# A change to a kernel

A Trainium2 kernel in Tile. Each change is traced through the code before it is run; then its result is given, and at the end why.

## The inputs

From the reference program:

~~~python
D_MODEL = 1024
BATCH = 1
SEQ = 256
DEPTH = 1
GRID_W = 64
CTX_LEN = 256
N_HEADS_M = 4
HEAD_DIM_M = 128
W_M = N_HEADS_M * HEAD_DIM_M
N_HEADS_H = 4
HEAD_DIM_H = 128
W_H = N_HEADS_H * HEAD_DIM_H
CONV_K = 3
CHUNK_M = 64
CHUNK_H = 32
N_EXPERTS = 32
TOP_K = 4
D_EXPERT = D_MODEL
SWIGLU_LIMIT = 7.0
SWIGLU_ALPHA = 1.702
MOE_BLOCK = 256
EPS = 1e-6
SPLIT_SIZES = (2 * W_M, W_M, W_M, W_H, W_H, W_H, 2 * W_H, D_MODEL, D_MODEL, 4 * N_HEADS_M)
SPLIT_POINTS = tuple(np.cumsum(SPLIT_SIZES)[:-1].tolist())
N_IN = int(sum(SPLIT_SIZES))
kernel_name = 'hybrid_mlstm_hgrn2_moe_dit'
_drawn_inputs = setup_inputs
def setup_inputs(seed: int = 0) -> dict:
    key = jax.random.key(seed)
    ks = jax.random.split(key, 32)
    nrm = jax.random.normal
    D, F, E, H = D_MODEL, D_EXPERT, N_EXPERTS, N_HEADS_M
    i_bias = 0.1 * nrm(ks[10], (DEPTH, 2, H))
    f_bias = 3.0 + 3.0 * jax.random.uniform(ks[11], (DEPTH, 2, H))
    b_in = jnp.concatenate([0.02 * nrm(ks[12], (DEPTH, N_IN - 4 * H)),
                            jnp.concatenate([i_bias, f_bias], axis=1).reshape(DEPTH, 4 * H)], axis=-1)
    return {
        'x': nrm(ks[0], (BATCH, SEQ, D)),
        'c': nrm(ks[1], (BATCH, D)),
        'ctx': nrm(ks[2], (BATCH, CTX_LEN, D)),
        'c_ctx': nrm(ks[3], (D,)),
        'w_ada': 0.5 * D ** -0.5 * nrm(ks[4], (DEPTH, D, 6 * D)),
        'b_ada': 0.02 * nrm(ks[5], (DEPTH, 6 * D)),
        'norm_mix_pre': 1.0 + 0.05 * nrm(ks[6], (DEPTH, D)),
        'norm_mix_post': 1.0 + 0.05 * nrm(ks[7], (DEPTH, D)),
        'norm_ffn_pre': 1.0 + 0.05 * nrm(ks[8], (DEPTH, D)),
        'norm_ffn_post': 1.0 + 0.05 * nrm(ks[9], (DEPTH, D)),
        'w_in': D ** -0.5 * nrm(ks[13], (DEPTH, D, N_IN)),
        'b_in': b_in,
        'conv_w': (CONV_K * CONV_K) ** -0.5 * nrm(ks[14], (DEPTH, CONV_K, CONV_K, 2 * W_M)),
        'lb_raw': 0.1 * nrm(ks[15], (DEPTH + 1, 2, W_H)),
        'm_norm': 1.0 + 0.05 * nrm(ks[16], (DEPTH, W_M)),
        'h_norm': 1.0 + 0.05 * nrm(ks[17], (DEPTH, W_H)),
        'w_pa': W_M ** -0.5 * nrm(ks[18], (DEPTH, W_M, D)),
        'w_pb': W_H ** -0.5 * nrm(ks[19], (DEPTH, W_H, D)),
        'w_out': D ** -0.5 * nrm(ks[20], (DEPTH, D, D)),
        'w_router': D ** -0.5 * nrm(ks[21], (DEPTH, D, E)),
        'b_router': 0.01 * nrm(ks[22], (DEPTH, E)),
        'w_gu': D ** -0.5 * nrm(ks[23], (DEPTH, E, D, 2 * F)),
        'b_gu': 0.02 * nrm(ks[24], (DEPTH, E, 2 * F)),
        'w_dn': F ** -0.5 * nrm(ks[25], (DEPTH, E, F, D)),
        'b_dn': 0.02 * nrm(ks[26], (DEPTH, E, D)),
    }
def setup_inputs(seed=0):
    import zlib
    import numpy as np
    out = dict(_drawn_inputs(seed))
    spreads = {}
    factors = {'norm_ffn_post': 3.786, 'lb_raw': 8.0, 'b_router': 4.083, 'b_gu': 8.0, 'b_dn': 8.0}
    for name, (base, spread) in spreads.items():
        noise = np.random.default_rng([zlib.crc32(name.encode()), seed]).standard_normal(out[name].shape)
        drawn = base * np.exp(spread * noise) if base else spread * noise
        out[name] = __import__('jax').numpy.asarray(drawn.astype(out[name].dtype))
    for name, factor in factors.items():
        out[name] = (out[name] * factor).astype(out[name].dtype)
    return out
~~~

## The kernel

This version passes the check below. Parts that the changes do not touch are left out, as marked.

~~~python
from contextlib import ExitStack
import concourse.bass as bass
import concourse.tile as tile
from concourse import mybir
from concourse._compat import with_exitstack
F32 = mybir.dt.float32
F32R = mybir.dt.float32r
BF = mybir.dt.bfloat16
I32 = mybir.dt.int32
U32 = mybir.dt.uint32
AF = mybir.ActivationFunctionType
OP = mybir.AluOpType
AX = mybir.AxisListType
PSUM = bass.MemoryType.PSUM
P = 128
D = 1024
KB = 8
T = 256
# ... lines 19 to 27 left out
MQ, MK, MV, MO = 0, 512, 1024, 1536
HQ, HI, HG, HF = 2048, 2560, 3072, 3584
GA, GB, MG = 4608, 5632, 6656
C_ID, C_TRI, C_IOT, C_ROW, C_CM = 0, 128, 256, 320, 352
C_LM = C_CM + 256
NCONST = C_LM + NTERM * 32
def _constants():
    import numpy as np
    c = np.zeros((P, NCONST), np.float32)
    p = np.arange(P)
    c[:, C_ID:C_ID + P] = np.eye(P)
    c[:, C_CM:C_CM + P] = np.where(p[:, None] <= p[None, :], 0.0, NEG)
    c[:, C_CM + P:C_CM + 2 * P] = np.where(p[:, None] >= p[None, :], 0.0, NEG)
    s = (p % 32)[:, None]
    t = np.arange(32)[None, :]
    term = 0
    for b in LEVELS[2:]:
        same = s // (2 * b) == t // (2 * b)
        c[:, C_LM + 32 * term:][:, :32] = same & (s % (2 * b) < b) & (t % (2 * b) >= b)
        c[:, C_LM + 32 * (term + 1):][:, :32] = same & (s % (2 * b) >= b) & (t % (2 * b) < b)
        term += 2
    c[:, C_LM + 32 * term:][:, :32] = s == t
    c[:, C_TRI:C_TRI + P] = p[:, None] < p[None, :]
    c[:, C_IOT:C_IOT + 64] = np.arange(64)[None, :]
# ... lines 52 to 63 stand in the diff
        if dbg is not None and name in dbg:
            nc.gpsimd.dma_start(dbg[name], ap)
    def pool(name, space=None, stack=ctx):
        kw = {} if space is None else {"space": space}
        return stack.enter_context(tc.tile_pool(name=name, bufs=1, reuse_waits="tile", **kw))
    def bcast_rows(vec, n):
        return bass.AP(tensor=vec.tensor, offset=vec.offset, ap=[[0, P], [1, n]])
    cp = pool("cp")
    keep = pool("keep")
    ident = cp.tile([P, P], F32, name="ident")
    tri = cp.tile([P, P], BF, name="tri")
    onb = cp.tile([P, P], BF, name="onb")
    idb = cp.tile([P, P], BF, name="idb")
    iot = cp.tile([P, CAP], F32, name="iot")
    ecol = cp.tile([P, E], F32, name="ecol")
    wr_sb = cp.tile([P, KB, E], F32, name="wr_sb")
    s2c = cp.tile([P, KB], F32, name="s2c")
    a2c = cp.tile([P, KB], F32, name="a2c")
    br_sb = cp.tile([P, E], F32, name="br_sb")
    eps = cp.tile([P, 1], F32, name="eps")
    bgu = cp.tile([P, 512], F32, name="bgu")
    yss = cp.tile([P, 16], F32, name="yss")
    nwt = [cp.tile([P, w], F32, name=f"nwt{i}") for i, w in enumerate((1,) * 12 + (16,) * 2 + (2,) * 4)]
    one1 = cp.tile([P, 1], F32, name="one1")
    nc.vector.memset(one1, 1.0)
# ... lines 89 to 95 stand in the diff
    hmh = keep.tile([P, 4 * 512], F32, name="hmh")
    h_m, h_h = (hmh[:, i * D:(i + 1) * D].rearrange("p (c f) -> p c f", c=2) for i in range(2))
    xs = hmh.rearrange("p (k t) -> p k t", k=KB)
    pst = ExitStack()
    px = pool("px", PSUM)
    psm = pst.enter_context(tc.tile_pool(name="psm", bufs=1, space=PSUM, side="right", reuse_waits="tile"))
    pmm_ = ExitStack()
    pmm = pool("pmm", PSUM, pmm_)
    front = ExitStack()
    ada_sb = ctx.enter_context(tc.tile_pool(name="fa", bufs=1, side="right", reuse_waits="tile")).tile(
        [P, 2, 512], F32, name="ada_sb")
    rpool = lambda name, stack: stack.enter_context(tc.tile_pool(name=name, bufs=1, side="right", reuse_waits="tile"))
# ... lines 108 to 114 stand in the diff
    fp = pool("fp", stack=fps)
    qT = fp.tile([P, HM, T], F32, name="qT")
    kT = fp.tile([P, HM, NTOK], F32, name="kT")
    img = [fp.tile([P, 6, 66], F32, name=f"img{i}") for i in range(2)]
    cim = fp.tile([P, 258], F32, name="cim")
    msk = fp.tile([P, NCONST - C_CM], F32, name="msk")
    cmask = msk[:, 0:256].rearrange("p (d t) -> p d t", d=2)
    lmask = msk[:, 256:].rearrange("p (n t) -> p n t", t=32)
    mgb = fp.tile([P, 2], F32, name="mgb")
    wmg = fp.tile([P, KB, 16], F32, name="wmg")
    bvi = fp.tile([P, 2, 512], F32, name="bvi")
    shc = fp.tile([P, 2, KB], F32, name="shc")
    scc = fp.tile([P, 2, KB], F32, name="scc")
    lb = fp.tile([P, 8], F32, name="lb")
    olb = fp.tile([P, 8], F32, name="olb")
# ... lines 130 to 144 stand in the diff
        t = sp.tile([P, KB, 512], F32, name="aw", tag="aw", bufs=2)
        for h in range(2):
# ... lines 147 to 158 stand in the diff
    nc.gpsimd.memset(cim, 0.0)
    def ada_load(c0, k):
        w = raw_tile()
        nc.sync.dma_start(w, w_ada[k * P:(k + 1) * P, c0:c0 + 2048])
        return w
    def ada_mm(bank, w, k):
        for j in range(4):
            nc.tensor.matmul(bank[32 * j:32 * j + 32, :], cs[:, k, :], w[:, 512 * j:512 * j + 512],
                             start=(k == 0), stop=(k == KB - 1), skip_group_check=True)
# ... lines 168 to 175 stand in the diff
        return load
    n_split = [0]
    def split_tiles():
        n_split[0] += 1
        return [(ring0, ring1)[n_split[0] % 2].tile([P, 2048], F32R, name="wp", tag=t) for t in ("wh", "wl")]
    def split(w, eng):
        hi, lo = split_tiles()
        nc.scalar.copy(hi, w)
        eng.tensor_tensor(lo, w, hi.bitcast(F32), op=OP.subtract)
        return hi, lo
    def mm3(o, ls, rs, late):
        n = len(ls)
# ... lines 188 to 216 stand in the diff
        nc.scalar.activation(lb, lb, AF.Sigmoid)
    def rstd_begin(dst, src, n):
        w = dst.shape[-1]
        a, t = (nwt.pop()[:, 0:w] for _ in range(2))
        nc.vector.tensor_scalar(a, src, -0.5 / n, -0.5 * EPS, op0=OP.mult, op1=OP.add)
        nc.scalar.activation(dst, src, AF.Ln, bias=eps, scale=1.0 / n)
        ex = nc.scalar.activation(dst, dst, AF.Exp, scale=-0.5)
        def finish():
            nc.vector.tensor_mul(t, dst, dst)
            nc.vector.tensor_mul(t, t, a)
            nc.vector.scalar_tensor_tensor(dst, t, 1.5, dst, op0=OP.add, op1=OP.mult)
            return ex
        return finish
# ... lines 230 to 233 left out
    def after(instructions):
        stack = ExitStack()
# ... lines 236 to 250 left out
    def tokens_T(toks):
        for i in range(2):
            for g in range(2):
                tp = psm.tile([P, 4, P], F32, name="tp", tag="A", bufs=2)
                for k in range(4):
                    tps.append(nc.tensor.transpose(tp[:, k], toks[:, i, (4 * g + k) * P:(4 * g + k + 1) * P], ident))
                dst = xs[:, 4 * g:4 * g + 4, i * P:(i + 1) * P]
                if g == 0:
                    nc.vector.tensor_copy(dst, tp)
                else:
                    nc.scalar.copy(dst, tp)
    def modulate(r, ks=range(KB)):
        for k in ks:
            sl = slice(r * T, (r + 1) * T)
            nc.vector.tensor_scalar(xh[:, k, sl], xs[:, k], scc[:, r, k:k + 1], shc[:, r, k:k + 1], op0=OP.mult,
                                    op1=OP.add)
            nc.scalar.activation(xs[:, k], xs[:, k], AF.Identity, scale=scc[:, r, k:k + 1], bias=shc[:, r, k:k + 1])
            nc.vector.tensor_sub(xl[:, k, sl], xs[:, k], xh[:, k, sl].bitcast(F32))
    def win(c0):
# ... lines 270 to 282 stand in the diff
            for j in range(4):
                nc.tensor.matmul(bank[32 * j:32 * j + 32, :], cs[:, 2 * j + s, :], ada_w[i][:, 2 * j + s],
                                 start=(s == 0), stop=(s == 1), skip_group_check=True)
        nc.vector.tensor_copy(mrow, bank)
    def ada_b(i):
        mt = psm.tile([P, 4, P], F32, name="mt", tag="tr", bufs=1)
        for s in range(4):
            nc.tensor.transpose(mt[:, s], mrow[:, s * P:(s + 1) * P], ident)
        nc.vector.tensor_reduce(msum, mt.rearrange("p s (j r) -> p s r j", r=32)[:, :, 0:2], AX.X, OP.add)
        two = slice(2 * i, 2 * i + 2)
        col = lambda c0: cols[:, c0 + 2 * i:c0 + 2 * i + 2][:, None, :].to_broadcast([P, 2, 2])
        rs_ = lambda h: msum[:, 2 * h:2 * h + 2].rearrange("p s r -> p r s")
        nc.vector.tensor_add(shc[:, :, two], rs_(0), col(B_ADA))
        nc.vector.tensor_add(scc[:, :, two], rs_(1), col(B_ADA + 8))
        nc.vector.scalar_tensor_tensor(scc[:, :, two], scc[:, :, two], 1.0, col(N_PRE), op0=OP.add, op1=OP.mult)
        modulate(0, (2 * i, 2 * i + 1))
    def first_mm(u, i):
        for k in (2 * i, 2 * i + 1):
# ... lines 301 to 336 stand in the diff
            first_mm(u, 3)
        in_order.pop()
    bi = lambda col: cols[:, B_IN + col // P:B_IN + col // P + 1]
    work = []
    sig = []
    hexp = []
    estack = []
    def step(n=1):
        for _ in range(n):
            while work:
                try:
                    next(work[0])
                    break
                except StopIteration:
                    work.pop(0)
    def blocks_T(n, *evac, late=0):
        def run(hi, lo):
            h3, l3 = (a.rearrange("p (k f) -> p k f", k=KB) for a in (hi, lo))
            for j, ev in enumerate(evac):
                def blk(j=j, ev=ev):
                    b = mm_bank()
                    cs_ = slice(j * P, (j + 1) * P)
                    mm3(b[:, 0:n], [(h3[:, k, cs_], l3[:, k, cs_]) for k in range(KB)],
                        [(xh[:, k, 0:n], xl[:, k, 0:n]) for k in range(KB)], late)
# ... lines 361 to 363 left out
    def blocks_N(ev):
        def run(hi, lo):
            h3, l3 = (a.rearrange("p (k f) -> p k f", k=KB) for a in (hi, lo))
            for i in range(2):
                def blk(i=i):
                    b = mm_bank()
                    for c2 in range(2):
                        ts_ = slice((2 * i + c2) * P, (2 * i + c2 + 1) * P)
                        mm3(b[:, c2 * 256:(c2 + 1) * 256], [(xh[:, k, ts_], xl[:, k, ts_]) for k in range(KB)],
# ... lines 373 to 376 left out
    hg1 = ExitStack()
    hg2 = ExitStack()
    st.close()
    vps = ExitStack()
# ... lines 381 to 399 left out
    def ev_hq(j):
        def ev(b):
            sg = hq_.tile([P, T], F32, name="sg", tag="sg", bufs=2)
            with after([cex]):
                sig.append(nc.scalar.activation(sg, b[:, 0:T], AF.Sigmoid, bias=bi(HQ + j * P)))
            nc.vector.scalar_tensor_tensor(hqT[:, j], b[:, 0:T], bi(HQ + j * P), sg, op0=OP.add, op1=OP.mult)
        return ev
    def ev_hf(r):
        def ev(b):
            if r % 4 < 2:
                sig.append(nc.scalar.activation(lf[r], b, AF.Sigmoid, bias=bi(HF + r * P)))
                sig.append(nc.scalar.activation(kk[r], b, AF.Sigmoid, bias=nb[:, r:r + 1], scale=-1.0))
# ... lines 412 to 419 left out
    def log_f(r):
        nc.scalar.activation(lf[r], lf[r], AF.Ln, scale=olb[:, r:r + 1], bias=lb[:, r:r + 1])
        nc.vector.tensor_scalar(kk[r], kk[r], olb[:, r:r + 1], None, op0=OP.mult)
    def last_heads():
        sg2 = []
        with after(hexp):
            for r in (2, 6, 3, 7):
                sg2.append(nc.scalar.activation(kk[r], lf[r], AF.Sigmoid, scale=-1.0))
                sg2.append(nc.scalar.activation(lf[r], lf[r], AF.Sigmoid))
        estack.append(exp_table(sg2))
# ... lines 430 to 432 left out
    def hgrn_head(h):
        q = hqT[:, h]
        rl = (h, 4 + h)
        A = hq_.tile([P, 2, T], F32, name="A", tag="A_", bufs=1)
        nc.vector.tensor_tensor_scan(A[:, 0], scm[0], lf[rl[0]][:, 0:T], 0.0, OP.mult, OP.add)
        nc.vector.tensor_tensor_scan(A[:, 1, ::-1], scm[1][:, ::-1], lf[rl[1]][:, 0:T][:, ::-1], 0.0, OP.mult, OP.add)
# ... lines 439 to 442 left out
        nc.vector.tensor_tensor_scan(G[:, 0, 0:T - 1][:, ::-1], one, lf[rl[0]][:, T + 1:NTOK][:, ::-1], 0.0, OP.mult, OP.add)
        nc.vector.tensor_tensor_scan(G[:, 1, 1:T], one, lf[rl[1]][:, T:NTOK - 1], 0.0, OP.mult, OP.add)
        hexp.append(nc.scalar.activation(G, G, AF.Exp))
# ... lines 446 to 451 left out
        nc.gpsimd.tensor_tensor(ks, kk[rl[0]][:, 0:T], kk[rl[1]][:, 0:T], op=OP.add)
        yield
        for d in range(2):
            qh, kh = (1, 0) if d == 0 else (0, 1)
            for li, B in enumerate(LEVELS):
# ... lines 457 to 463 left out
            hexp.append(nc.scalar.activation(X[:, d], X[:, d], AF.Exp))
# ... lines 465 to 467 left out
            hexp.append(nc.scalar.activation(Y[:, d, 0:2], A[:, d].rearrange("p (c t) -> p c t", c=2), AF.Exp))
            hexp.append(nc.scalar.activation(Y[:, d, 2], A[:, d, last * P:(last + 1) * P], AF.Exp, bias=end))
            hexp.append(nc.scalar.activation(Y[:, d, 3], A[:, d, first * P:(first + 1) * P], AF.Exp, scale=-1.0, bias=end))
# ... lines 471 to 474 left out
        for d in range(2):
            qh, kh = (1, 0) if d == 0 else (0, 1)
            kc = kk[rl[d]][:, 0:T]
            for li, B in enumerate(LEVELS):
# ... lines 479 to 484 left out
        tr = psm.tile([P, 2, 2, P], F32, name="trh", tag="tr", bufs=1)
        for d in range(2):
            for ch in range(2):
                nc.tensor.transpose(tr[:, d, ch], G[:, d, ch * P:(ch + 1) * P], ident)
        kt = hq_.tile([P, 2, 2, P], F32, name="kt", tag="kt", bufs=1)
        nc.scalar.activation(kt, tr, AF.Identity)
        hs = slice(h * P, (h + 1) * P)
        yield
        so = psm.tile([P, 2, P], F32, name="so", tag="O", bufs=1)
# ... lines 494 to 513 left out
        for ch in range(2):
            db = psm.tile([P, NTERM, 32], F32, name="db", tag="A", bufs=2)
# ... lines 516 to 526 left out
            nc.vector.tensor_reduce(ds_, dm.rearrange("p n t -> p t n"), AX.X, OP.add)
# ... lines 528 to 531 left out
        for ch in range(2):
            o = psm.tile([P, P], F32, name="ho_", tag="O", bufs=1)
# ... lines 534 to 538 left out
    def ev_conv(blk, with_ctx):
        wcol = lambda t: cols2[:, CONV + 8 * t + blk:CONV + 8 * t + blk + 1]
        def ev(b):
# ... lines 542 to 546 left out
            for t in range(9):
# ... lines 548 to 550 left out
                else:
                    nc.vector.scalar_tensor_tensor(y3, src, wcol(t), y3, op0=OP.mult, op1=OP.add)
            if with_ctx:
                nc.scalar.activation(cim[:, 1:257], b[:, T:NTOK], AF.Identity, bias=bi(blk * P))
                for t in range(3):
# ... lines 556 to 558 left out
                    else:
                        nc.vector.scalar_tensor_tensor(y[:, T:NTOK], src, wcol(3 + t), y[:, T:NTOK], op0=OP.mult,
                                                       op1=OP.add)
# ... lines 562 to 564 left out
    def mlstm_pool():
        hg1.close()
        M["stack"] = ExitStack()
# ... lines 568 to 572 left out
    def gates():
        mp, gi, gf, ga_, gb_, cone, gcol = (M[n] for n in ("mp", "gi", "gf", "ga", "gb", "one", "gcol"))
        for t_ in (gi, gf, gb_):
            nc.gpsimd.memset(t_, 0.0)
# ... lines 577 to 586 left out
        mm3(b, [(wz[:, k], wzl[:, k]) for k in range(KB)], [(xh[:, k], xl[:, k]) for k in range(KB)], 0)
        swap = lambda a: a.rearrange("p (h t) -> p h t", h=2)[:, ::-1, :]
        halves = lambda a: a.rearrange("p (h t) -> p h t", h=2)
        for dst, base, col in ((gi, 0, 0), (gf, 64, 1)):
            nc.scalar.activation(halves(dst[0:4]), swap(b[base:base + 4, :]), AF.Identity)
            nc.scalar.activation(dst[32:36], b[base + 32:base + 36, :], AF.Identity)
            nc.vector.tensor_scalar(dst, dst, mgb[0:R36, col:col + 1], None, op0=OP.add)
        nc.vector.scalar_tensor_tensor(ga_, gf, -1.0, gf, op0=OP.mult, op1=OP.min)
        nc.scalar.activation(ga_, ga_, AF.Exp)
        nc.scalar.activation(ga_, ga_, AF.Ln, bias=1.0)
        yield
        nc.vector.scalar_tensor_tensor(gf, gf, 0.0, ga_, op0=OP.min, op1=OP.subtract)
        nc.vector.tensor_tensor_scan(gb_[0:4], cone[0:4], gf[0:4], 0.0, OP.mult, OP.add)
        nc.vector.tensor_tensor_scan(gb_[32:36, ::-1], cone[32:36], gf[32:36, ::-1], 0.0, OP.mult, OP.add)
# ... lines 601 to 604 left out
        nc.vector.scalar_tensor_tensor(gb_, gb_, -1.0, ga_, op0=OP.mult, op1=OP.subtract)
        nc.vector.tensor_scalar(ga_, ga_, -1.0, None, op0=OP.mult)
        yield
        tg = psm.tile([P, 8, R36], F32, name="tg", tag="tr", bufs=1)
        for i, src in enumerate((gi, gb_)):
            for ch in range(4):
                nc.tensor.transpose(tg[:, 4 * i + ch], src[:, ch * P:(ch + 1) * P], ident[0:R36, 0:R36])
        nc.scalar.activation(gcol[:, 0:4], tg[:, 0:4], AF.Identity)
        nc.scalar.activation(gcol[:, 4:8], tg[:, 4:8], AF.Exp)
    def silu_qk():
        sg = hq_.tile([P, 2, NTOK], F32, name="csg", tag="Y")
        n_ = 0
        for h in range(HM):
            for a, n, sc in ((qT[:, h], T, float(P) ** -0.5), (kT[:, h], NTOK, None)):
                g = sg[:, n_ % 2, 0:n]
                n_ += 1
                sig.append(nc.scalar.activation(g, a, AF.Sigmoid))
                if sc is None:
# ... lines 623 to 638 left out
    def mlstm_head(h):
        mp, ga_ = M["mp"], M["ga"]
        sA = psm.tile([P, 2, T], F32, name="sA", tag="A", bufs=2)
        sB = psm.tile([P, 2, T], F32, name="sB", tag="A", bufs=2)
# ... lines 643 to 646 left out
        mb = psm.tile([P, 2, T], F32, name="mb", tag="tr", bufs=1)
        for d in range(2):
            lat = slice(T, NTOK) if d == 0 else slice(0, T)
            r = 32 * d + h
            nc.tensor.matmul(mb[:, d], ident[0:R36, r:r + 1].to_broadcast([R36, P]), ga_[:, lat], start=True, stop=True)
# ... lines 652 to 654 left out
        for d in range(2):
            nc.vector.tensor_tensor(nx[:, d, 0:3:2], nm[:, d].rearrange("p (c t) -> p c t", c=2),
                                    cmask[:, d:d + 1].to_broadcast([P, 2, P]), op=OP.add)
# ... lines 658 to 660 left out
        for d in range(2):
            wt = mp.tile([P, 7, P], F32, name="wt", tag=f"wt{d}", bufs=1)
            for ch in range(2):
                exps.append(nc.scalar.activation(wt[:, 2 * ch:2 * ch + 2], nm[:, d].rearrange("p (c t) -> p c t", c=2),
                                                 AF.Exp, bias=g_col(d, 0, True, ch, h)))
            lo, hi = ((4, 6), (6, 7)) if d == 0 else ((4, 5), (5, 7))
            for ch, (a, z) in enumerate((lo, hi)):
                exps.append(nc.scalar.activation(wt[:, a:z], nx[:, d, a - 4:z - 4], AF.Exp, bias=g_col(d, 0, False, ch, h)))
# ... lines 669 to 676 left out
            W.append(wt)
        yield
        for tch in range(2):
            o = psm.tile([P, 2, P + 1], F32, name="mo_", tag="O", bufs=1)
            for d in range(2):
# ... lines 682 to 687 left out
                for n, (blk, vch) in enumerate(terms):
# ... lines 689 to 695 left out
            nc.vector.reciprocal(dn2, dn2)
            dst = h_m[:, tch, h * P:(h + 1) * P]
            nc.vector.tensor_scalar(dst, o[:, 0, 0:P], dn2[:, 0:1], None, op0=OP.mult)
            nc.vector.scalar_tensor_tensor(dst, o[:, 1, 0:P], dn2[:, 1:2], dst, op0=OP.mult, op1=OP.add)
            yield
    exps = []
    L = {}
    def late_pool():
        hg2.close()
        L["stack"] = ExitStack()
# ... lines 706 to 711 left out
        L["hj"] = ada_sb[:, 0]
    def ada_rest():
        for i in range(8):
            nc.gpsimd.dma_start(ada_sb[32 * (i % 4):32 * (i % 4) + 1, i // 4, :],
                                b_ada[2048 + 512 * i:2560 + 512 * i].rearrange("(a b) -> a b", a=1))
        for hf in range(2):
# ... lines 718 to 721 left out
            nc.vector.tensor_add(ada_sb[:, hf], ada_sb[:, hf], b)
    def router_columns():
        t = psm.tile([P, 4, P], F32, name="s2t", tag="tr", bufs=1)
        ji = lambda a: a.rearrange("p (j i) -> p j i", j=2)
        for hf, rows_, dst in ((0, slice(64, 128, 32), s2c), (1, slice(0, 64, 32), a2c)):
            for i in range(4):
                nc.tensor.transpose(t[:, i], ada_sb[:, hf, i * P:(i + 1) * P], ident)
            nc.vector.tensor_copy(ji(dst), t[:, :, rows_].rearrange("p i j -> p j i"))
        nc.vector.scalar_tensor_tensor(a2c, a2c, 1.0, cols[:, N_FFN:N_FFN + KB], op0=OP.add, op1=OP.mult)
        b = psm.tile([P, E], F32, name="sbp", tag="tr", bufs=1)
# ... lines 732 to 735 left out
    def ada_rows():
        router_columns()
        dr = tc.dram_tile([8, 512], F32, name="dr")
        for hf in range(2):
            nc.sync.dma_start(dr[4 * hf:4 * hf + 4, :], ada_sb[0:P:32, hf])
        for i, dst, vec in ((0, L["g1n"], n_mix_post[0]), (3, g2n, n_ffn_post[0])):
# ... lines 742 to 750 left out
    def unit(load, run, before=None, after_=None):
        units.append((load, run, before, after_))
# ... lines 753 to 755 left out
    mq_ = [None if cc == 0 else (win(MQ + 256 * cc), blocks_T(T, ev_conv(2 * cc, False), ev_conv(1 + 2 * cc, False))) for cc in range(2)]
    mk_ = [(win(MK + 256 * cc), blocks_T(NTOK, ev_conv(4 + 2 * cc, True), ev_conv(5 + 2 * cc, True))) for cc in range(2)]
    hf_ = [(win(HF + 128 * r), blocks_T(NTOK, ev_hf(r), ev_hf(r + 1))) for r in (0, 4, 2, 6)]
    hi_ = [(win(HI + 256 * cc), blocks_N(ev_hi(cc))) for cc in range(2)]
    mv_ = [(win(MV + 256 * cc), blocks_N(ev_v(cc))) for cc in range(2)]
    def to_hgrn():
        silu_qk()
        estack.append(exp_table(sig))
# ... lines 764 to 770 left out
    def to_mlstm():
        step(100)
        mlstm_pool()
        work.append(gates())
# ... lines 775 to 789 left out
    def head_norms():
# ... lines 791 to 801 left out
        with after(exps[-8:] + [ex]):
            sg3.append(nc.scalar.activation(gmo, gmo, AF.Sigmoid))
            for j in range(HM):
                sg = hj[:, (j % 2) * T:(j % 2) * T + T]
                sg3.append(nc.scalar.activation(sg, ghg[:, j], AF.Sigmoid))
                nc.gpsimd.tensor_tensor(ghg[:, j], ghg[:, j], sg, op=OP.mult)
            for j in range(2):
                sg3.append(nc.scalar.activation(gga[:, 4 * j:4 * j + 4], gga[:, 4 * j:4 * j + 4], AF.Sigmoid))
        for i, (src, gate, nrm) in enumerate(((h_m, gmo, MN), (h_h, ghg, HN))):
            for h in range(HM):
                tr = psm.tile([P, 2, P], F32, name="tra", tag="A", bufs=2)
                for ch in range(2):
                    sl = src[:, ch, h * P:(h + 1) * P]
                    nc.vector.tensor_scalar(sl, sl, hss[:, 8 * i + 4 * ch + h:8 * i + 4 * ch + h + 1], None, op0=OP.mult)
                    nc.tensor.transpose(tr[:, ch], sl, ident)
                nc.vector.scalar_tensor_tensor(gate[:, h], tr.rearrange("p c t -> p (c t)"),
                                               cols2[:, nrm + h:nrm + h + 1], gate[:, h], op0=OP.mult, op1=OP.mult)
                hi, lo = L["aT"][:, 0, i], L["aT"][:, 1, i]
                nc.scalar.copy(hi[:, h], gate[:, h])
                nc.vector.tensor_sub(lo[:, h], gate[:, h], hi[:, h].bitcast(F32))
    sg3 = []
    first = True
    for c0, n, cnt_ in ((HG, "hg", 2), (MO, "mo", 2), (GA, "ga", 4), (GB, "gb", 4)):
        for cc in range(cnt_):
            unit(win(c0 + 256 * cc), blocks_T(T, ev_gate(n, c0, 2 * cc), ev_gate(n, c0, 2 * cc + 1)),
                 to_late if first else head_norms if (n, cc) == ("gb", 2) else None)
            first = False
    def prep(u):
        w = u[0]()
        return split(w, nc.gpsimd if n_split[0] % 3 == 2 and n_split[0] < 25 else nc.vector)
    cur = prep(units[0])
    ctmp = xr[:, 0:3 * D].rearrange("p (c d) -> p c d", c=3)
    nc.sync.dma_start(ctmp[:, 0:2], ctxt.rearrange("(t p) d -> p t d", p=P))
    cex = normalised(ctmp[:, 0:2], 1, ctmp[:, 2])
    def small_loads():
        nc.sync.dma_start(msk, consts[:, C_CM:NCONST])
# ... lines 838 to 846 stand in the diff
        nc.vector.tensor_copy(idb, tmp[:, C_ID:C_ID + P])
        nc.vector.tensor_copy(iot, tmp[:, C_IOT:C_IOT + CAP])
        nc.vector.tensor_copy(ecol, tmp[:, C_ROW:C_ROW + E])
        nc.sync.dma_start(wr_sb, w_router.rearrange("(k p) e -> p k e", p=P))
        nc.sync.dma_start(br_sb, bcast_rows(b_router, E))
        nc.sync.dma_start(bgu, b_gu.rearrange("e (j f) -> (e j) f", f=512))
    first_ev = [ev_hq(j) for j in range(4)] + [ev_conv(0, False), ev_conv(1, False)]
    for i in (4, 5, 0, 1, 2, 3):
        first_ev[i](fb[i // 2][:, (i % 2) * T:(i % 2 + 1) * T])
    ctx_tokens()
    for i, u in enumerate(units):
        if u[2]:
            u[2]()
# ... lines 860 to 880 left out
    moe = ExitStack()
# ... lines 882 to 892 left out
    def load_gu(e, i, fill=True):
        t = chunk().rearrange("p (k f) -> p k f", k=2)
        part = lambda j, n=1: nc.sync.dma_start(t[:, j:j + n], w_gu[e, (2 * i + j) * P:(2 * i + j + n) * P, :]
# ... lines 896 to 899 left out
    def load_dn(e, i, n=4):
        t = chunk().rearrange("p (k f) -> p k f", k=4)
        for j in range(0, 4, n):
            nc.sync.dma_start(t[:, j:j + n], w_dn[e, (4 * i + j) * P:(4 * i + j + n) * P, :]
                              .rearrange("(k p) f -> p k f", p=P))
        return t
    merges = [half(w_pa, 0, HM, 0, 512), half(w_pb, 0, HM, 0, 512), half(w_pa, 0, HM, 512, 512),
              half(w_pb, 0, HM, 512, 512)]
    mraw = [merges[0]()]
    gu_first = [load_gu(0, i) for i in range(2)]
    mraw.append(merges[1]())
    t, load_c2 = load_gu(0, 2, False)
    gu_first.append(t)
    load_c2(0)
    wout = [half(w_out, 0, KB, 256 * i, 256) for i in range(4)]
# ... lines 915 to 919 left out
    yh, yl = (xl.rearrange("p k t -> p (k t)")[:, i * 2 * D:(i + 1) * 2 * D].rearrange("p (k t) -> p k t", t=T)
              for i in range(2))
    wo = [None] * 4
    def split_out(q_, hl_, eng, w):
        nc.scalar.copy(hl_[0], w)
        eng.tensor_tensor(hl_[1], w, hl_[0].bitcast(F32), op=OP.subtract)
        wo[q_] = [a.rearrange("p (k f) -> p k f", k=KB) for a in hl_]
# ... lines 927 to 929 left out
    gu_first.append(t)
    def parts_of(blks):
        for blk in blks:
            nc.scalar.copy(yh[:, blk], gga[:, blk])
        for blk in blks:
            low_part(blk)
    for n_ in range(4):
# ... lines 937 to 941 left out
        if n_ == 0:
            for j in range(2):
                nc.scalar.activation(ggb[:, 4 * j:4 * j + 4], ggb[:, 4 * j:4 * j + 4], AF.Sigmoid)
# ... lines 945 to 947 left out
        elif n_ == 2:
# ... lines 949 to 952 left out
            for q_o, t in ((2, L["moh"].rearrange("p a k t -> p (a k t)")), (3, hmh)):
                nc.sync.dma_start(t.rearrange("p (k f) -> p k f", k=KB),
                                  w_out[:, 256 * q_o:256 * q_o + 256].rearrange("(k p) f -> p k f", p=P))
# ... lines 956 to 959 left out
        for j2, blk in enumerate(blks):
            b = mm_bank()
            for j in range(2):
                cs_ = slice((2 * j2 + j) * P, (2 * j2 + j + 1) * P)
                mm3(b[:, j * T:(j + 1) * T], [(wh_[:, k, cs_], wl_[:, k, cs_]) for k in range(HM)],
# ... lines 965 to 978 left out
    trT = ada_sb[:, 1, 0:2 * P]
    hb1 = ada_sb.rearrange("p a b -> p (a b)").bitcast(BF).rearrange("p (c d) -> p c d", c=2)
    lsum = ada_sb[:, 1, 256:320].rearrange("p (c e) -> p c e", c=2)
    toks_ = [slice(ch * P, (ch + 1) * P) for ch in range(2)]
    banks_ = {}
    def terms(ch, q_, part, ks):
        b = banks_.setdefault((ch, q_ // 2), None)
        if b is None:
# ... lines 987 to 1001 left out
    def residual(ch, hf):
        hs_, r1 = halves_[hf], yss[:, ch:ch + 1]
        nc.vector.scalar_tensor_tensor(x1[:, ch, hs_], ybuf[:, ch, hs_], r1, x1[:, ch, hs_], op0=OP.mult, op1=OP.add)
# ... lines 1005 to 1035 left out
    trT = ada_sb[:, 1, 0:2 * P]
    lsum = ada_sb[:, 1, 256:320].rearrange("p (c e) -> p c e", c=2)
# ... lines 1038 to 1050 left out
    def turned(ch, g):
        tr = psm.tile([P, 4, P], F32, name="trr", tag="A", bufs=2)
        for k in range(4):
            nc.tensor.transpose(tr[:, k], x1[:, ch, (4 * g + k) * P:(4 * g + k + 1) * P], ident)
        return tr
    def logits(ch):
        lT = psm.tile([P, P], F32, name="lT", tag="O", bufs=1)
# ... lines 1058 to 1062 left out
    def logits_back(ch, lT):
        l_sb = trT[:, ch * P:(ch + 1) * P]
        nc.scalar.copy(l_sb, lT)
        lgs[ch] = psm.tile([P, 4, E], F32, name="lgs", tag="tr", bufs=1)
        nc.tensor.transpose(lgs[ch].rearrange("p k e -> p (k e)"), l_sb, ident)
    def select(ch):
        nc.vector.tensor_reduce(lsum[:, ch], lgs[ch].rearrange("p k e -> p e k"), AX.X, OP.add)
        nc.vector.scalar_tensor_tensor(lg[:, ch], lsum[:, ch], yss[:, 2 + ch:3 + ch], br_sb, op0=OP.mult, op1=OP.add)
# ... lines 1071 to 1075 left out
        with nc.allow_low_precision("sums of at most one 1"):
            nc.vector.tensor_reduce(mbf[:, ch], eq[:, ch].rearrange("p j e -> p e j"), AX.X, OP.add)
    def biases(e, n=CAP):
# ... lines 1079 to 1082 left out
        for u in range(2):
            for g in range(G):
                j, c0 = divmod(D * u + W * g, 512)
                nc.tensor.matmul(banks[u][n * g:n * g + n, :], ident[:, 4 * e + j:4 * e + j + 1].to_broadcast([P, n]),
                                 bgu[:, c0:c0 + W], start=True, stop=False, skip_group_check=True)
        return banks
    def token_slots(ch):
        nc.vector.tensor_scalar(big[:, ch], mbf[:, ch], -BIG, BIG, op0=OP.mult, op1=OP.add)
        nc.vector.tensor_add(R[:, ch], rk[:, ch], big[:, ch])
        nc.vector.tensor_scalar(oh0[:, ch], iot, R[:, ch, 0:1], None, op0=OP.is_equal)
    def part(i, ch, hf, eng=nc.scalar):
        d, h, x_, r2 = hb[i][:, ch, halves_[hf]], h2[:, ch, halves_[hf]], x1[:, ch, halves_[hf]], yss[:, 2 + ch:3 + ch]
        if i == 2:
            eng.tensor_tensor(d, h, hb1[:, ch, halves_[hf]], op=OP.subtract)
        elif i == 1:
            nc.scalar.copy(d, h)
        else:
            nc.scalar.activation(d, x_, AF.Identity, scale=r2)
    def rest(ch, hf, eng):
        h, x_, r2, h0 = h2[:, ch, halves_[hf]], x1[:, ch, halves_[hf]], yss[:, 2 + ch:3 + ch], hb0[:, ch, halves_[hf]]
        if eng is nc.vector:
            eng.scalar_tensor_tensor(h, x_, r2, h0, op0=OP.mult, op1=OP.subtract)
        else:
            eng.tensor_scalar(h, x_, r2, None, op0=OP.mult)
            eng.tensor_tensor(h, h, h0, op=OP.subtract)
# ... lines 1108 to 1112 left out
    def modulated(xg, xp):
        for k in range(KB):
            nc.scalar.activation(xg[:, k], xp[:, k], AF.Identity, scale=a2c[:, k:k + 1], bias=s2c[:, k:k + 1])
# ... lines 1116 to 1120 left out
    nc.scalar.copy(xT[0][0], t00)
    nc.scalar.copy(xT[0][1], t01)
# ... lines 1123 to 1135 left out
    nc.scalar.copy(xT[1][1], t11)
# ... lines 1137 to 1142 left out
    rk = psm.tile([P, 3, E], F32, name="rk", tag="O", bufs=1)
# ... lines 1144 to 1184 left out
    nc.vector.tensor_scalar(big[:, 0, 0:4], big[:, 0, 0:4], float(CAP), None, op0=OP.add)
    nc.vector.tensor_reduce(cmax, big[:, 0], AX.X, OP.max)
    nc.vector.tensor_scalar(tsm, top[:, :, 0], -1.0, None, op0=OP.mult)
    for ch in range(2):
        nc.scalar.activation(tw[:, ch], top[:, ch, 0:4], AF.Exp, bias=tsm[:, ch:ch + 1])
    nc.vector.tensor_reduce(tsm, tw, AX.X, OP.add)
    nc.vector.reciprocal(tsm, tsm)
# ... lines 1192 to 1194 left out
    nc.vector.tensor_reduce(wsel, eq.rearrange("p c j e -> p c e j"), AX.X, OP.add)
# ... lines 1196 to 1204 left out
    def sum_bias():
        wtp = pm.tile([P, T], F32, name="wtp", tag="sc", bufs=2)
        for ch in range(2):
            nc.tensor.transpose(wtp[:, ch * P:(ch + 1) * P], wT4[:, ch].rearrange("p j e -> p (j e)"), ident)
# ... lines 1209 to 1216 left out
    def load_gus(e):
        gu = gu_first if e == 0 else []
        while len(gu) < 4:
            gu.append(load_gu(e, len(gu)))
# ... lines 1221 to 1248 left out
    def gate_up(e, banks, gu, xg, n=CAP, between=()):
# ... lines 1250 to 1261 left out
        nc.scalar.activation(s, g, AF.Sigmoid, scale=1.702)
        nc.vector.tensor_scalar(u, banks[1], 7.0, -7.0, op0=OP.min, op1=OP.max)
        nc.vector.scalar_tensor_tensor(u, u, 1.0, g, op0=OP.add, op1=OP.mult)
        nc.vector.tensor_mul(u, u, s)
        return u
    def act_T(u, n=CAP):
# ... lines 1268 to 1270 left out
        for j in range(J):
            nc.tensor.transpose(tp[:, j].rearrange("p g c -> p (g c)"), u[:, j * P:(j + 1) * P], ident)
# ... lines 1273 to 1276 left out
    def down_mm(dn, aT_, hf, n=CAP):
# ... lines 1278 to 1285 left out
        nc.scalar.copy(ys[0], b)
        nc.vector.tensor_sub(ys[1], b, ys[0].bitcast(F32))
    def scatter(e, ohT, hf, first=False):
        for ch in range(2):
# ... lines 1290 to 1295 left out
            else:
                nc.vector.scalar_tensor_tensor(dst, s, wsel[:, ch, e:e + 1], dst, op0=OP.mult, op1=OP.add)
    def more_slots(e, gu, dn, first):
        nc.vector.tensor_scalar(R[:, :, e], R[:, :, e], -float(first), None, op0=OP.add)
# ... lines 1300 to 1304 left out
    def down_last(e, dn, aT_, ohT):
# ... lines 1306 to 1311 left out
        estack.append(exp_table([nc.scalar.copy(ys[0], b)]))
        nc.vector.tensor_sub(ys[1], b, ys[0].bitcast(F32))
        for ch in range(2):
            for hf in range(2):
# ... lines 1316 to 1320 left out
                nc.vector.scalar_tensor_tensor(dst, s, wsel[:, ch, e:e + 1], dst, op0=OP.mult, op1=OP.add)
# ... lines 1322 to 1331 left out
    for e in range(E):
# ... lines 1333 to 1335 left out
        if prev:
            pe, pdn, pu, paT, pohT = prev
            k = 1 if 1 < e <= NE else 4
            def first_half():
                if pe < NE:
                    paT.append(act_T(pu))
# ... lines 1342 to 1351 left out
        if e == NE:
            with after([spread]):
                for q_ in range(4):
                    nc.gpsimd.dma_start(bdn[32 * q_:32 * q_ + 32], b_dn[:, 256 * q_:256 * q_ + 256])
# ... lines 1356 to 1367 left out
    order = [i for n, i in enumerate(order) if n not in ((6 * E - 1) % NR, (6 * E - 2) % NR)]
# ... lines 1369 to 1373 left out
                gu, dn = [load_gu(e, i) for i in range(4)], [load_dn(e, i) for i in range(2)]
                for i in range((T - first) // 32):
                    more_slots(e, gu, dn, CAP if i == 0 and e < NE else 32)
    e, dn, _, aT_, ohT = prev
    down_last(e, dn, aT_[0], ohT)
    for ch in range(2):
        r = yss[:, 4 + ch:5 + ch]
        nc.vector.tensor_add(r, yss[:, 2 * ch:2 * ch + 1], yss[:, 2 * ch + 1:2 * ch + 2])
        rstd_of(r, r, D)
        for hf in range(2):
            hs_ = slice(512 * hf, 512 * hf + 512)
            nc.vector.scalar_tensor_tensor(acc[:, ch, hs_], acc[:, ch, hs_], r, g2n[:, hs_], op0=OP.mult, op1=OP.mult)
            nc.vector.tensor_add(x1[:, ch, hs_], x1[:, ch, hs_], acc[:, ch, hs_])
# ... lines 1387 to 1396 stand in the diff
    import concourse.tile as _tile
    from concourse import mybir as _mybir
# ... lines 1399 to 1406 stand in the diff
        dt = _mybir.dt.from_np(_np.dtype(dtype))
        args.append(nc.dram_tensor(f"out_{i}_dram", shape, dt, kind="ExternalOutput").ap())
    with _tile.TileContext(nc) as tc:
        layer_kernel(tc, *args)
    r = _run(nc, [arrays], core_ids=[0])
    return r.results[0]["out_0_dram"]
~~~

## The check

Each version is built for the chip and then run in the instruction-level simulator with its race detector on. The run must end, and the outputs must be finite and agree with the reference within bounds. A version can fail by a data race, a semaphore race, a deadlock, NaN or inf, wrong values, a read of memory that it has not written, or a refusal by the build. The simulator fills memory that was never written with NaN and refuses most reads of bytes that still belong to an earlier tile. Tile gives a tile its slot at its first write; tiles of one tag take their slots in the order in which the code first writes them, while other ready work may be reordered; a deadlock over slots is found when the kernel is built. The race detector takes semaphore waits and drains, with what follows from them, as order. Queue order serves between TensorE's matmuls and transposes, except in the row-tile case below; on another engine it does not order a compute instruction's write after an earlier compute instruction's read, whatever the distance. It also counts as data races, when nothing orders them, two engines on one PSUM bank and 32-partition quadrant, reads included; two matmuls from different row tiles of one tiling mode into one bank and quadrant; and two Pool instructions in which different Q7 cores both read or both write the same 16 partitions, the cores being counted from each operand's start partition. A wait on an engine's compute instruction covers its earlier compute instructions. Most reads of SBUF or PSUM bytes last written under another tensor's name are refused, padding included.

## Change 1, to the kernel above

~~~diff
--- before.py
+++ after.py
@@ -52,12 +52,11 @@
     c[:, C_ROW:C_ROW + 32] = np.arange(32)[None, :]
     return c
 @with_exitstack
-def layer_kernel(ctx: ExitStack, tc, x, c, ctxt, c_ctx, w_ada, b_ada, n_mix_pre, n_mix_post, n_ffn_pre,
-                 n_ffn_post, w_in, b_in, conv_w, lb_raw, m_norm, h_norm, w_pa, w_pb, w_out, w_router,
-                 b_router, w_gu, b_gu, w_dn, b_dn, consts, out, dbg=None):
+def layer_kernel(ctx: ExitStack, tc, x, ctxt, w_ada, b_ada, n_mix_post, n_ffn_post, w_in, b_in, w_pa, w_pb, w_out,
+                 w_router, b_router, w_gu, b_gu, w_dn, b_dn, consts, vecs, out, dbg=None):
     nc = tc.nc
     x, ctxt, out = x[0], ctxt[0], out[0]
-    w_ada, b_ada, w_in, b_in, conv_w = w_ada[0], b_ada[0], w_in[0], b_in[0], conv_w[0]
+    w_ada, b_ada, w_in, b_in = w_ada[0], b_ada[0], w_in[0], b_in[0]
     w_pa, w_pb, w_out, w_router, b_router = w_pa[0], w_pb[0], w_out[0], w_router[0], b_router[0]
     w_gu, b_gu, w_dn, b_dn = w_gu[0], b_gu[0], w_dn[0], b_dn[0]
     def show(name, ap):
@@ -89,7 +88,7 @@
     nc.vector.memset(eps, EPS)
     nc.vector.memset(onb, 1.0)
     B_ADA, N_PRE, B_IN, N_FFN = 0, 48, 56, 108
-    CONV, LB, MN, HN = 0, 72, 88, 92
+    CONV, LB, MN, HN, COND = 0, 72, 88, 92, 96
     g2n = keep.tile([P, D], F32, name="g2n")
     xr = keep.tile([P, 4 * D], F32, name="xr")
     x1, h2 = (xr[:, i * 2 * D:(i + 1) * 2 * D].rearrange("p (c d) -> p c d", c=2) for i in range(2))
@@ -108,7 +107,7 @@
     fxh = rpool("fxh", ctx)
     fx, ringr, ring0, ring1, fs = (rpool(n, front) for n in ("fx", "ringr", "ring0", "ring1", "fs"))
     cols = fs.tile([P, 116], F32, name="cols")
-    cols2 = fs.tile([P, 96], F32, name="cols2")
+    cols2 = fs.tile([P, 112], F32, name="cols2")
     xl = fx.tile([P, KB, NTOK], F32R, name="xl")
     xh = fxh.tile([P, KB, NTOK], F32R, name="xh", tag="c8")
     fps = ExitStack()
@@ -130,15 +129,15 @@
     nb = fp.tile([P, 8], F32, name="nb")
     ss = fp.tile([P, 4], F32, name="ss")
     cs = fp.tile([P, KB, 32], F32, name="cs")
-    csig = fp.tile([P, 2, 16], F32, name="csig")
+    csig = fp.tile([P, 16], F32, name="csig")
     msum = fp.tile([P, 4, 2], F32, name="msum")
     def raw_tile():
         return ringr.tile([P, 2048], F32, name="w", tag="w", bufs=2)
     st = ExitStack()
     sp = pool("sp", stack=st)
-    rows = sp.tile([P, P], F32, name="rows")
-    rowc = bgu[0:16, 0:P]
-    rows2 = sp.tile([P, P], F32, name="rows2")
+    rows = sp.tile([P, 3 * P + 2], F32, name="rows")
+    rows2 = rows[:, P:2 * P]
+    nc.vector.tensor_copy(ident, rows[:, 2 * P:3 * P])
     x_sb = x1
     mrow = bgu
     def ada_cols(i):
@@ -147,12 +146,11 @@
             nc.sync.dma_start(t[:, :, 256 * h:256 * h + 256], w_ada[:, D * h + 256 * i:D * h + 256 * i + 256]
                               .rearrange("(k p) f -> p k f", p=P))
         return t
-    nc.sync.dma_start(rowc[0:8], c[0].rearrange("(a b) -> a b", b=P))
-    nc.sync.dma_start(rowc[8:16], c_ctx.rearrange("(a b) -> a b", b=P))
-    nc.sync.dma_start(ident, consts[:, C_ID:C_ID + P])
-    nc.sync.dma_start(x_sb, x.rearrange("(t p) d -> p t d", p=P))
+    nc.sync.dma_start(rows, vecs)
+    for i in range(2):
+        nc.sync.dma_start(x_sb[:, i], x[i * P:(i + 1) * P, :])
     ada_w = [ada_cols(0)]
-    for t_ in (mgb, ada_sb, cs):
+    for t_ in (ada_sb, cs):
         nc.vector.memset(t_, 0.0)
     for i in range(2):
         nc.gpsimd.memset(img[i], 0.0)
@@ -168,8 +166,8 @@
     def mm_bank():
         return pmm.tile([P, 512], F32, name="mm", tag="mm", bufs=3)
     def half(w_, k0, nk, c0, n):
-        def load():
-            w = raw_tile()
+        def load(w=None):
+            w = raw_tile() if w is None else w
             nc.sync.dma_start(w.rearrange("p (k f) -> p k f", f=n),
                               w_[k0 * P:(k0 + nk) * P, c0:c0 + n].rearrange("(k p) f -> p k f", p=P))
             return w
@@ -188,29 +186,19 @@
         for i, (a, b) in enumerate(((0, 0), (0, 1), (1, 0)) if late == 0 else ((0, 0), (1, 0), (0, 1))):
             for k in range(n):
                 nc.tensor.matmul(o, ls[k][a], rs[k][b], start=(i + k == 0), stop=(i == 2 and k == n - 1))
-    def conditions():
-        tc_ = psm.tile([P, 16], F32, name="tc_", tag="tr", bufs=1)
-        nc.tensor.transpose(tc_, rowc, ident[0:16, 0:16])
-        nc.vector.tensor_copy(csig[:, 1], tc_)
-        nc.scalar.activation(csig[:, 0], csig[:, 1], AF.Sigmoid)
-        nc.scalar.dma_start(rows[0:48], b_ada.rearrange("(a b) -> a b", b=P))
-        nc.scalar.dma_start(rows[48:56], n_mix_pre[0].rearrange("(a b) -> a b", b=P))
-        nc.scalar.dma_start(rows[56:108], b_in[0:6656].rearrange("(a b) -> a b", b=P))
-        nc.scalar.dma_start(rows[108:116], n_ffn_pre[0].rearrange("(a b) -> a b", b=P))
-        nc.scalar.dma_start(rows2[0:72], conv_w.rearrange("i j (a b) -> (i j a) b", b=P))
-        nc.scalar.dma_start(rows2[72:88], lb_raw.rearrange("l d (a b) -> (l d a) b", b=P))
-        nc.scalar.dma_start(rows2[88:92], m_norm[0].rearrange("(a b) -> a b", b=P))
-        nc.scalar.dma_start(rows2[92:96], h_norm[0].rearrange("(a b) -> a b", b=P))
-        nc.vector.tensor_mul(cs[:, :, 0:2], csig[:, 1].rearrange("p (r k) -> p k r", k=KB),
-                             csig[:, 0].rearrange("p (r k) -> p k r", k=KB))
     def columns():
-        tcol = psm.tile([P, 116], F32, name="tcol", tag="tr", bufs=1)
-        nc.tensor.transpose(tcol, rows[0:116], ident[0:116, 0:116])
-        nc.vector.tensor_copy(cols, tcol)
+        tcol = psm.tile([P, 2, 116], F32, name="tcol", tag="tr", bufs=1)
+        for i, n in ((1, 112), (0, 116)):
+            nc.tensor.transpose(tcol[:, i, 0:n], rows[0:n, i * P:(i + 1) * P], ident[0:n, 0:n])
+        nc.vector.tensor_copy(cols2, tcol[:, 1, 0:112])
+        cc_ = cols2[:, COND:COND + 16]
+        nc.scalar.activation(csig, cc_, AF.Exp, scale=-1.0)
+        nc.vector.tensor_scalar(csig, csig, 1.0, None, op0=OP.add)
+        nc.vector.reciprocal(csig, csig)
+        nc.vector.tensor_mul(cs[:, :, 0:2], cc_.rearrange("p (r k) -> p k r", k=KB), csig.rearrange("p (r k) -> p k r", k=KB))
+        nc.vector.tensor_copy(cols, tcol[:, 0, 0:116])
         nc.vector.tensor_scalar(nb, cols[:, B_IN + HF // P:B_IN + HF // P + 8], -1.0, None, op0=OP.mult)
-        tcol2 = psm.tile([P, 96], F32, name="tcol2", tag="O", bufs=1)
-        nc.tensor.transpose(tcol2, rows2[0:96], ident[0:96, 0:96])
-        nc.vector.tensor_copy(cols2, tcol2)
+        nc.vector.tensor_copy(mgb, rows[:, 3 * P:3 * P + 2])
     def bounds():
         nc.vector.tensor_sub(lb, cols2[:, LB:LB + 8], cols2[:, LB + 8:LB + 16])
         nc.scalar.activation(olb, lb, AF.Sigmoid, scale=-1.0)
@@ -270,13 +258,13 @@
         return half(w_in, 0, KB, c0, 256)
     NF = 3
     fw = []
-    def first_w(i):
-        w = win((HQ, HQ + 256, MQ)[i])()
+    def load_w(i):
         hl_ = split_tiles() if i < 2 else [sp.tile([P, 2048], F32R, name=n) for n in ("w2h", "w2l")]
-        nc.scalar.copy(hl_[0], w)
-        nc.vector.tensor_tensor(hl_[1], w, hl_[0].bitcast(F32), op=OP.subtract)
-        fw.append([a.rearrange("p (k f) -> p k f", k=KB) for a in hl_])
-    abank = {}
+        fw.append([a.rearrange("p (k f) -> p k f", k=KB) for a in [win((HQ, HQ + 256, MQ)[i])(None if i < 2 else sp.tile([P, 2048], F32, name="w2"))] + hl_])
+    def first_w(u, i):
+        w, hi, lo = (a[:, 2 * i:2 * i + 2] for a in fw[u])
+        nc.scalar.copy(hi, w)
+        nc.vector.tensor_tensor(lo, w, hi.bitcast(F32), op=OP.subtract)
     def ada_a(i):
         bank = psm.tile([P, 512], F32, name="ada", tag="O", bufs=1)
         for s in range(2):
@@ -301,36 +289,46 @@
             for j in range(2):
                 cs_ = slice(j * P, (j + 1) * P)
                 for n, (a, b) in enumerate(((0, 0), (0, 1), (1, 0))):
-                    nc.tensor.matmul(fb[u][:, j * T:(j + 1) * T], fw[u][a][:, k, cs_], (xh, xl)[b][:, k, 0:T],
+                    nc.tensor.matmul(fb[u][:, j * T:(j + 1) * T], fw[u][1 + a][:, k, cs_], (xh, xl)[b][:, k, 0:T],
                                      start=(k + j + n == 0), stop=(k == KB - 1 and n == 2), skip_group_check=True)
     fb = [mm_bank() for _ in range(NF)]
+    load_w(0)
+    ada_w.append(ada_cols(1))
+    load_w(1)
     with tc.manual_schedule():
         in_order.append(True)
-        conditions()
         columns()
         normalised(x_sb, 0, h2[:, 0])
         ada_a(0)
-        first_w(0)
         tokens_T(x_sb)
         ada_b(0)
-        ada_w.append(ada_cols(1))
+        first_w(0, 0)
         ada_a(1)
-        first_w(1)
         first_mm(0, 0)
+        first_w(0, 1)
+        first_w(1, 0)
         ada_b(1)
+        first_mm(0, 1)
+        first_w(1, 1)
+        first_mm(1, 0)
+        first_w(0, 2)
         ada_w.append(ada_cols(2))
-        first_mm(0, 1)
+        load_w(2)
         ada_a(2)
-        first_mm(1, 0)
         first_mm(1, 1)
-        first_w(2)
+        first_w(1, 2)
         ada_b(2)
+        first_w(2, 0)
+        first_mm(0, 2)
+        first_w(2, 1)
+        first_mm(1, 2)
         ada_w.append(ada_cols(3))
-        first_mm(0, 2)
-        first_mm(1, 2)
         ada_a(3)
-        for i in range(2):
-            first_mm(2, i)
+        first_mm(2, 0)
+        first_mm(2, 1)
+        first_w(2, 2)
+        for u in range(NF):
+            first_w(u, 3)
         ada_b(3)
         first_mm(2, 2)
         for u in range(NF):
@@ -838,9 +836,6 @@
         nc.sync.dma_start(bvi[:, 0], bcast_rows(b_in[MV:MV + 512], 512))
         nc.sync.dma_start(bvi[:, 1], bcast_rows(b_in[HI:HI + 512], 512))
         nc.sync.dma_start(wmg, w_in[:, MG:MG + 16].rearrange("(k p) f -> p k f", p=P))
-        for g, (col, pp) in enumerate(((0, 0), (0, 32), (1, 0), (1, 32))):
-            nc.sync.dma_start(mgb[pp:pp + 4, col:col + 1],
-                              b_in[MG + 4 * g:MG + 4 * g + 4].rearrange("(a b) -> a b", b=1))
         tmp = hq_.tile([P, 352], F32, name="tmp", tag="Y")
         nc.sync.dma_start(tmp, consts[:, 0:352])
         nc.vector.tensor_copy(tri, tmp[:, C_TRI:C_TRI + P])
@@ -1387,10 +1382,23 @@
         nc.sync.dma_start(out[ch * P:(ch + 1) * P], x1[:, ch])
     estack.pop().close()
     moe.close()
-_INS = ["x", "c", "ctx", "c_ctx", "w_ada", "b_ada", "norm_mix_pre", "norm_mix_post", "norm_ffn_pre", "norm_ffn_post",
-        "w_in", "b_in", "conv_w", "lb_raw", "m_norm", "h_norm", "w_pa", "w_pb", "w_out", "w_router", "b_router",
-        "w_gu", "b_gu", "w_dn", "b_dn"]
+_INS = ["x", "ctx", "w_ada", "b_ada", "norm_mix_post", "norm_ffn_post", "w_in", "b_in", "w_pa", "w_pb", "w_out", "w_router",
+        "b_router", "w_gu", "b_gu", "w_dn", "b_dn"]
 _OUTS = [((1, 256, 1024), "float32")]
+def _arrays(inputs):
+    import numpy as np
+    a = {n: np.ascontiguousarray(inputs[n]) for n in _INS}
+    a["consts"] = _constants()
+    rows = lambda *ns: np.concatenate([np.asarray(inputs[n]).reshape(-1)[:MG if n == "b_in" else None].reshape(-1, P) for n in ns])
+    v = np.zeros((P, 3 * P + 2), np.float32)
+    v[:116, 0:P] = rows("b_ada", "norm_mix_pre", "b_in", "norm_ffn_pre")
+    v[:112, P:2 * P] = rows("conv_w", "lb_raw", "m_norm", "h_norm", "c", "c_ctx")
+    v[:, 2 * P:3 * P] = a["consts"][:, C_ID:C_ID + P]
+    g = np.asarray(inputs["b_in"]).reshape(-1)[MG:MG + 16]
+    for i in range(4):
+        v[32 * (i % 2):32 * (i % 2) + 4, 3 * P + i // 2] = g[4 * i:4 * i + 4]
+    a["vecs"] = v
+    return a
 def kernel(**inputs):
     import numpy as _np
     import concourse.bacc as _bacc
@@ -1399,8 +1407,7 @@
     from concourse.bass_utils import run_bass_kernel_spmd as _run
     nc = _bacc.Bacc("TRN2", target_bir_lowering=False, num_devices=1)
     arrays, args = {}, []
-    for name in _INS + ["consts"]:
-        a = _constants() if name == "consts" else _np.ascontiguousarray(inputs[name])
+    for name, a in _arrays(inputs).items():
         arrays[f"in_{name}_dram"] = a
         args.append(nc.dram_tensor(f"in_{name}_dram", a.shape, _mybir.dt.from_np(a.dtype), kind="ExternalInput").ap())
     for i, (shape, dtype) in enumerate(_OUTS):
~~~

### Trace

1. Hunks in order.
- The signature drops c, c_ctx, the two pre norms, conv_w, lb_raw, m_norm and h_norm, and adds `vecs`.
- `COND = 96`; `cols2` goes from 96 to 112 columns.
- `csig` becomes [P, 16].
- `rows` becomes [P, 386]; `rows2` becomes a view of it; `rowc` goes; `ident` is now filled by a VectorE copy out of `rows`.
- The DMAs to `rowc` and `ident` go; one DMA fills `rows`; x is loaded in two pieces; `mgb` leaves the memset list.
- `half`'s `load` takes an optional tile.
- `conditions` goes, and `columns` does both transposes, the conditions and `mgb`.
- `first_w` is split into `load_w(i)` and `first_w(u, i)`; a tile `w2` joins pool `sp`.
- The manual schedule is reordered.
- The four `mgb` DMAs in `small_loads` go.
- `_arrays` builds `vecs` on the host.

2. Host packing. `b_ada` gives 6144/128 = 48 rows, `norm_mix_pre` 8, `b_in` up to MG = 6656 gives 52, `norm_ffn_pre` 8: 116 in all, matching B_ADA 0, N_PRE 48, B_IN 56, N_FFN 108. The second block: conv 9·1024/128 = 72, lb 2·2·512/128 = 16, then 4, 4, 8 and 8: 112, matching LB 72, MN 88, HN 92, COND 96. Columns 256 to 383 hold the identity, which `_constants` puts at `C_ID:C_ID + P` of `consts`. Shapes agree.

3. Is `mgb` the same? The old DMAs put group g at (column, partition) = (0,0), (0,32), (1,0), (1,32). The host writes row 32·(i%2) and column 384 + i//2, for i = 0 to 3: the same places. The rest are zeros, as the old memset left. `nc.vector.tensor_copy(mgb, rows[:, 3 * P:3 * P + 2])` covers all 128 partitions. Same data.

4. Who writes `rows` before each read of it? The new sequence of code is
`rows = sp.tile([P, 3 * P + 2], F32, name="rows")`,
`rows2 = rows[:, P:2 * P]`,
`nc.vector.tensor_copy(ident, rows[:, 2 * P:3 * P])`,
and only afterwards, below `def ada_cols`, `nc.sync.dma_start(rows, vecs)`.
The copy is a direct statement of `layer_kernel`, not the body of a function called later. So it is traced before the only write of `rows`. Could a later dependency turn it round? Dependencies follow the order in which code is traced: a read followed by a write gives the DMA a wait on the copy (write after read), never the copy a wait on the DMA. The copy therefore reads columns 256 to 383 of a tile that nothing has written. `rows` is a fresh tile of the pool `sp`, opened just above; no printed line puts data under that name earlier.

5. Does any other line fill `ident` later and hide this? The old `nc.sync.dma_start(ident, consts[:, C_ID:C_ID + P])` is removed by the diff. `small_loads` copies `tmp[:, C_ID:C_ID + P]` to `idb`, not to `ident`. So `ident` keeps what the copy found. Its first use is in `columns()`, `nc.tensor.transpose(tcol[:, i, 0:n], ..., ident[0:n, 0:n])`, which would use that content; everything after would be spoilt too. The fault is met at the copy itself: a read of memory never written (NaN fill), or bytes not held under the tile's own name. Since a tile takes its slot at its first write, and this read comes before that write, a refusal at build is also conceivable, but no printed line shows it.

6. The remaining places, briefly. PSUM tile `tcol` is [P, 2, 116] fp32, 928 bytes, one bank. Two transposes into it use disjoint columns, and neither accumulates, so the Trainium skill's PSUM page's clearing of written bits over the whole bank does not harm the first one's data. `cols2` reads `tcol[:, 1, 0:112]`, written in full by n = 112; `cols` reads 116. All written.

7. Conditions: `csig = exp(-c)`, plus 1, reciprocal, times c: SiLU, in place of the earlier Sigmoid times c. `cc_` and `csig` both rearrange "(r k)" with r = 2, c first and c_ctx second, as before. `cs` is zeroed by the memset before its columns 0:2 are written. Fine.

8. `load_w`: for i = 0, 1, raw tiles of tag "w" (two slots) and one hi/lo pair each. i = 2 uses `w2`, `w2h`, `w2l` in `sp`. `sp` grows by 8192 bytes for `w2` and 544 for `rows` (1544, padded to 1568, against 512 + 512); the SBUF total cannot be formed from the printed lines. `fw[u]` is [w, hi, lo], so `fw[u][1 + a]` picks hi or lo. `first_w(u, i)` splits k = 2i, 2i+1, just the blocks that `first_mm(u, i)` reads.

9. Order in the schedule: first_w(0,0) before first_mm(0,0); (0,1), (1,0) and (1,1) before first_mm(0,1) and (1,0); (1,1) before first_mm(1,1); (0,2) and (1,2) before their matmuls; (2,0) and (2,1) before first_mm(2,0) and (2,1); (2,2) before first_mm(2,2); the k = 6, 7 pieces for all u before the last loop. Tag "aw" has two slots: `ada_cols(2)` comes after `ada_a(0)`, `ada_cols(3)` after `ada_a(1)`. No cycle shows.

10. Weighing. The copy of `ident` precedes the only write of its source, on every schedule, and nothing rewrites `ident`. That is certain and is met at about the first VectorE instruction that reads data. NaN onward is its consequence; a refusal by the build is the lesser alternative. The forecast is that the version fails by a read of memory that was never written.

Verdict before the run: it reads memory that it has not written, or goes out of bounds (chance of passing: 3 in 100).

### Result

The version read memory that it had not written, or went out of bounds.

~~~text
RuntimeError: Attempt to read data for sbuf tensor rows_158 (id: 64) accessed memory that's uninitialized
~~~

## Trying a fix

Step 4 of the trace found this fault. The message's `rows_158` is the tile `rows`, read by `nc.vector.tensor_copy(ident, rows[:, 2 * P:3 * P])`, which stands above `nc.sync.dma_start(rows, vecs)`, its only write. A repair has to put the copy after that DMA.

~~~diff
--- before.py
+++ after.py
@@ -138,5 +138,4 @@
     rows = sp.tile([P, 3 * P + 2], F32, name="rows")
     rows2 = rows[:, P:2 * P]
-    nc.vector.tensor_copy(ident, rows[:, 2 * P:3 * P])
     x_sb = x1
     mrow = bgu
@@ -148,4 +147,5 @@
         return t
     nc.sync.dma_start(rows, vecs)
+    nc.vector.tensor_copy(ident, rows[:, 2 * P:3 * P])
     for i in range(2):
         nc.sync.dma_start(x_sb[:, i], x[i * P:(i + 1) * P, :])
~~~

With the copy behind the DMA, it waits for the load and reads the identity that `_arrays` packs into columns 256 to 383. The transposes in `columns()` then get a written `ident`. No tile is added by the patch. What remains is the change's own risk, which the early stop hid: the room that `w2` takes in `sp`, and the slot order of the raw tiles and split rings under the manual schedule. Passing is likely. Chance of passing: 80 in 100.

The patched version passed the check.

The pass confirms that the order of the copy and the DMA was the fault, and that `w2` and the tiles of the new schedule fit and run; the patched version was not run on a chip. Two points of the try go too far. The early stop did not hide the room for `w2` or a deadlock over slots: the check builds before it runs, and the first message is a read met in the run, so the build had already placed the tiles. It hid the values and races that come after the read. Nor does a repair have to move the copy: loading `ident` by its own DMA, as before the change, would also remove the read. The patch cures it. The wait of the copy on the DMA is the data dependency itself, so no order beyond need is added, and no part of the change is given up. No other printed place shows the same slip.

## Why change 1 failed

Tile takes dependencies in program order, so a read traced before the tile's only write gets no wait on that write; this follows from the code's order, and the check's description refuses a read of memory not yet written. Before the change `ident` was loaded by its own DMA from `consts`, so no such read existed.

A chip would be harmed too, though this is not run: `ident` would take whatever SBUF held, no printed line rewrites it, and every transpose through it would use that content.

The trace in hindsight. The trace's forecast was right, and by the true cause. Step 4 decided it; step 5 showed that no printed line fills `ident` later. Step 5's alternative, that "a refusal at build is also conceivable", is settled by the result: the message is an uninitialized read. The recounts hold: 48 + 8 + 52 + 8 = 116 rows, 72 + 16 + 4 + 4 + 8 + 8 = 112, 2·116·4 = 928 bytes, 386·4 = 1544. Step 9 puts `first_w(1, 1)` before `first_mm(0, 1)`, but the schedule has `first_mm(0, 1)` first. It does no harm, since `first_mm(0, 1)` reads only the pieces that `first_w(0, 1)` made, and `first_w(1, 1)` still precedes `first_mm(1, 1)`. Step 8 left the SBUF total open for want of printed lines; the patched version has the same tiles and passed, which settles that they fit. The schedule that step 9 reads is unchanged in it.

To carry over. Check that every read of a tile stands, in program order, after the write that fills the bytes it reads, since Tile derives its waits from that order. A copy that replaces a tile's own load, as here out of a packed tile, is such a read.
